# A change to a kernel

A Trainium2 kernel in raw Bass. Each change is traced through the code before it is run; then its result is given, and at the end why.

## The inputs

From the reference program:

~~~python
D_MODEL = 1024
BATCH = 1
SEQ = 256
DEPTH = 1
HG_HEADS = 8
HG_KEY_DIM = 128
HG_VAL_DIM = D_MODEL // HG_HEADS
HG_KEY = HG_HEADS * HG_KEY_DIM
HG_VAL = HG_HEADS * HG_VAL_DIM
HG_CHUNK = 64
SG_GROUPS = 8
SG_GROUP_DIM = 64
SG_WIDTH = SG_GROUPS * SG_GROUP_DIM
SG_CHUNK = 128
FFN_HIDDEN = ((8 * D_MODEL // 3 + 255) // 256) * 256
PLE_DIM = 256
EPS = 1e-6
IN_SPLITS = (HG_KEY, HG_KEY, HG_KEY, HG_VAL, HG_VAL, SG_WIDTH, SG_WIDTH, D_MODEL, D_MODEL)
N_IN = HG_KEY * 3 + HG_VAL * 2 + SG_WIDTH * 2 + D_MODEL * 2
HEAD_DIM_A = 64
N_HEADS_A = 8
WIDTH_A = N_HEADS_A * HEAD_DIM_A
DILATED_BRANCHES = ((128, 1), (512, 4), (2048, 16))
N_HEADS_B = 8
QK_NOPE_DIM = 64
QK_ROPE_DIM = 32
V_HEAD_DIM = 64
QK_HEAD_DIM_B = QK_NOPE_DIM + QK_ROPE_DIM
Q_LORA_RANK = 768
KV_LORA_RANK = 256
WIDTH_B = N_HEADS_B * V_HEAD_DIM
ROPE_THETA = 10000.0
MIX_WIDTH = WIDTH_A + WIDTH_B
D_FF = 4 * D_MODEL
REL_BUCKETS = 32
REL_MAX_DIST = 2048
Q_BLOCK = 128
IN_WIDTH = sum(IN_SPLITS_2)
def setup_inputs(seed=0):
    out = dict(first_inputs(seed))
    for name, value in second_inputs(seed + 1).items():
        if name != "x":
            out[name + "_2"] = value
    return out
def setup_inputs(seed=0):
    import zlib
    import numpy as np
    out = dict(_drawn_inputs(seed))
    spreads = {}
    factors = {'sg_ln_b': 5.306,
     'norm_mix_g_2': 5.322,
     'qnorm_a_g_2': 8.0,
     'knorm_a_g_2': 8.0,
     'cq_norm_g_2': 8.0,
     'ckv_norm_g_2': 8.0,
     'qnorm_b_g_2': 8.0,
     'knorm_b_g_2': 8.0,
     'norm_ffn_g_2': 5.669}
    for name, (base, spread) in spreads.items():
        noise = np.random.default_rng([zlib.crc32(name.encode()), seed]).standard_normal(out[name].shape)
        drawn = base * np.exp(spread * noise) if base else spread * noise
        out[name] = __import__('jax').numpy.asarray(drawn.astype(out[name].dtype))
    for name, factor in factors.items():
        out[name] = (out[name] * factor).astype(out[name].dtype)
    return out
~~~

## The kernel

This version passes the check below. Parts that the changes do not touch are left out, as marked.

~~~python
from contextlib import ExitStack
import numpy as np
import concourse.bass as bass
from concourse import mybir
F32 = mybir.dt.float32
F32R = mybir.dt.float32r
I32 = mybir.dt.int32
ALU = mybir.AluOpType
ACT = mybir.ActivationFunctionType
AX = mybir.AxisListType.X
P = 128
T = 256
# ... lines 13 to 15 left out
RING = 3
# ... lines 17 to 22 left out
U_ZV, U_ZU = 0, 2
# ... lines 24 to 27 left out
U_F1 = 43
PAIRS1 = FFN // 256
U_PG = U_F1 + 3 * PAIRS1
U_QA = U_PG + 4
U_KA, U_VA, U_CQ, U_CKV = U_QA + 2, U_QA + 4, U_QA + 6, U_QA + 9
U_KR, U_UK, U_UQ = U_QA + 10, U_QA + 11, U_QA + 12
U_WO = U_UQ + 3
U_F2 = U_WO + 4
PAIRS2 = FFN2 // 256
UNITS = U_F2 + 2 * PAIRS2
# ... lines 38 to 48 left out
def banks_of(u):
    if u in (U_WB, U_WB + 1, U_PLE) or U_UK <= u:
        return ()
    if U_F1 <= u < U_PG:
# ... lines 53 to 57 left out
    before, count = [], [0] * RING
# ... lines 59 to 64 left out
SIGNALS = {
    "sq": dict(n1=2, n3=4, n4=4, n5=4, n6=4),
    "st": dict(n1=1, o=1, n2=1, n3=1, n4=1, n5=1, sa=1, c=1, sb=1, n6=1),
    "rx": dict(n1=1, o=1, n2=1, n3=1, n4=1, n5=1, sa=1, c=1, sb=1, n6=1),
    "bc": dict(n1=1, o=4, n2=1, n3=1, n4=1, n5=1, sa=2, c=1, sb=4, n6=1),
    "bcs": dict(n1=1, n3=1, n4=1, n5=1, c=1, n6=1),
    "y": dict(a=2, m=4, n2=4, n4=4, c=4),
    "hi": dict(n1=4, a=2, b=2, m=4, p=1, n3=4, ff=4, n5=4, c=4, n6=4),
    "lo": dict(n1=4, a=2, b=2, m=4, p=1, n3=4, ff=4, n5=4, c=4, n6=4),
}
FOLDED = ("n1", "n2", "n3", "n4", "n5", "n6")
NORMS = ("n1", "n2", "n3", "n4", "n5", "c", "n6")
def z_index(u):
    return u - U_ZU if u < U_ZI else u - U_ZU - 4
def k_index(u):
    return (u - U_Q[0]) // 6 * 4 + (u - U_Q[0]) % 6 - 2
def before(kind, stage):
    stages = list(SIGNALS[kind])
    return sum(SIGNALS[kind][s] for s in stages[:stages.index(stage)])
def hgrn_schedule():
    steps = {}
    for g, first in enumerate((10, 18)):
        for lv in range(9):
            steps.setdefault(first + lv, []).append(("level", g, lv))
    for g, u in enumerate((20, 27)):
        steps.setdefault(u, []).append(("pv", g, 0))
# ... lines 91 to 94 left out
def build_blocks(nc, w, xT, pT, par, cst, lvl, sgw, sgb, lnr, rel, oneh, maskb, pos, out):
    scratch = nc.dram_tensor("bias_scratch", [HEADS, 512], F32, kind="Internal").ap()
    ctx = ExitStack()
    with ctx:
# ... lines 99 to 101 left out
        def sem(name):
            if name not in sems:
                sems[name] = ctx.enter_context(nc.semaphore(name))
            return sems[name]
# ... lines 106 to 108 left out
        xh = sb("xh", [P, 16, T], F32R)
        xl = sb("xl", [P, 16, T], F32R)
        x = sb("x", [P, DT, T])
        work = sb("work", [P, 88 * T])
# ... lines 113 to 154 left out
        mix, sq2, tmp2 = view(0, 8), view(8, 8), view(16, 8)
        sq3 = view(24, 8)
# ... lines 157 to 168 left out
        c8, sqc, yc = view(32, 8), view(48, 8), view(64, 8)
# ... lines 170 to 184 left out
        def _(sp):
# ... lines 186 to 191 left out
            with sp.Fori(1, UNITS // RING) as i:
# ... lines 193 to 203 left out
        def _(pool):
# ... lines 205 to 218 left out
            pool.wait_ge(sem("norm_stats"), before("st", "o") + 1)
# ... lines 220 to 240 left out
        def _(act):
            A = nc.scalar.activation
            def split_hi(u, slot=None, rounds=None):
# ... lines 244 to 248 left out
                A(whi[:, slot, :], raw[:, slot, :], ACT.Copy).then_inc(sem("hi_ready"), 1)
# ... lines 250 to 258 left out
            def split_x(name, y, dst, groups, n):
                for k in range(groups):
                    act.wait_ge(sem("act_y"), before("y", name) + n * (k + 1))
                    t = y.shape[1] // groups
                    A(xh[:, dst + k * t:dst + (k + 1) * t, :], y[:, k * t:(k + 1) * t, :], ACT.Copy)\
                        .then_inc(sem("act_hi"), 1)
            def gained_hi(name, gain, dst, k):
                for t in (2 * k, 2 * k + 1):
                    ins = A(xh[:, dst + t, :], x[:, t, :], ACT.Copy, scale=col(gain, t))
                ins.then_inc(sem("act_hi"), 1)
# ... lines 269 to 273 left out
            def bc_copy(name):
                act.wait_ge(sem("norm_bc"), before("bc", name) + 1)
                A(bcs[:, :], ps[7][:, T:2 * T], ACT.Copy).then_inc(sem("norm_bcs"), 1)
            for k in range(2):
                act.wait_ge(sem(("x_in", "x_in2")[k]), 16)
                A(sq1[:, 4 * k:4 * k + 4, :], x[:, 4 * k:4 * k + 4, :], ACT.Square).then_inc(sem("norm_sq"), 1)
            act.wait_ge(sem("par_in"), 16)
            split_hi(0)
            for k in range(4):
# ... lines 283 to 289 stand in the diff
            ahead(U_ZV + 1)
            filled(U_ZV + 1)
# ... lines 292 to 297 stand in the diff
                activated(u, zu[:, 2 * m:2 * m + 2, :], ACT.Gelu)
            steps = hgrn_schedule()
            def hgrn_act(kind, g, lv):
                H = G[g]
                if kind == "level" and lv in (0, 8):
                    act.wait_ge(sem(f"lv_mm{g}"), lv + 1)
                    for s in range(2):
                        cols = (s if lv == 0 else 1 - s) * P
                        A(H["S"][:, s, :, cols:cols + P], ps[3 + 2 * g + s][:, :].rearrange("p (h t) -> p h t", h=4),
                          ACT.Copy).then_inc(sem(f"lv_copy{g}"), 1)
                if kind == "pv":
                    act.wait_ge(sem(f"pv_mm{g}"), 1)
                    for s in range(2):
                        src = ps[3 + 2 * g + s][:, :].rearrange("p (h t) -> p h t", h=2)
                        A(H["q"][:, 2 * s:2 * s + 2, :], src, ACT.Copy)
                        A(sqo[g][:, 2 * s:2 * s + 2, :], src, ACT.Square).then_inc(sem(f"o_sq{g}"), 1)
            for u in range(4, 32):
                ahead(u)
                if u < U_ZI:
# ... lines 317 to 321 left out
                    else:
# ... lines 323 to 328 left out
                        for h in (2 * m, 2 * m + 1):
# ... lines 330 to 332 left out
                            ins = A(H["K"][part - 1][:, h, :], H["K"][part - 1][:, h, :], ACT.Copy, scale=lb[:, 2, c:c + 1])
                        ins.then_inc(sem("gates"), 1)
                elif u < U_GA:
                    if (u - U_ZI) % 2 == 1:
                        filled(u)
                        half = (u - U_ZI) // 2
                        for s in range(2):
                            evac(u - 1 + s, zi[:, s, half * 512:half * 512 + 512], ACT.Copy, scale=rtok[:, 0, s:s + 1])
# ... lines 341 to 346 left out
                if u == U_GB + 2:
                    split_x("a", afull, 8, 2, 1)
            filled(U_GB + 3)
            for k in range(2):
                A(xh[:, 2 * k:2 * k + 2, :], bout[:, 2 * k:2 * k + 2, :], ACT.Copy).then_inc(sem("act_hi"), 1)
            for u in range(U_WA, U_WOUT):
                ahead(u)
            split_x("m", merged, 8, 4, 1)
            for m in range(4):
# ... lines 356 to 358 left out
                A(sq2[:, 2 * m:2 * m + 2, :], two(ps[u % RING][:, :]), ACT.Square)
                for t in range(2):
                    ins = A(mix[:, 2 * m + t, :], ps[u % RING][:, t * T:(t + 1) * T], ACT.Copy, scale=col("mix_post", 2 * m + t))
                ins.then_inc(sem(f"evac{u % RING}"), 1)
                if m == 1:
                    act.wait_ge(sem("p_in"), 16)
                    A(xh[:, 6:8, :], pT_s, ACT.Copy).then_inc(sem("act_hi"), 1)
            for k in range(4):
                act.wait_ge(sem("n2_x"), k + 1)
                gained_hi("n3", "ffn_pre", 8, k)
                A(sq3[:, 2 * k:2 * k + 2, :], x[:, 2 * k:2 * k + 2, :], ACT.Square).then_inc(sem("norm_sq"), 1)
            ahead(U_PLE)
            filled(U_PLE)
            for b in range(4):
                A(plx[:, 2 * b:2 * b + 2, :], two(ps[3 + b][:, :]), ACT.Copy).then_inc(sem("ple_copy"), 1)
            def silu_pair(j):
                act.wait_ge(sem("gate_r"), j + 1)
                A(silu, silu, ACT.Silu).then_inc(sem("silu"), 1)
            def hidden_hi(j, hidden_name, tile, slot_h):
                act.wait_ge(sem(hidden_name + "_y"), j + 1)
                A(xh[:, tile:tile + 2, :], hid[slot_h], ACT.Copy).then_inc(sem(hidden_name + "_hi"), 1)
            def split_at(i, k):
                split_hi(6 * i + k, k % RING, 2 * i + k // RING)
            split_hi(U_F1 + RING)
            bc_copy("n3")
            split_hi(U_F1 + 1 + RING)
            silu_pair(0)
            hidden_hi(0, "hid", 0, 0)
            with act.Fori(0, (PAIRS1 - 1) // 2) as i:
                for c in range(2):
                    k = U_F1 + 2 + 3 * c
# ... lines 390 to 394 left out
            for b in range(4):
# ... lines 396 to 399 left out
                A(sq2[:, 2 * b:2 * b + 2, :], two(ps[3 + b][:, :]), ACT.Square).then_inc(sem("norm_sq"), 1)
            ahead(U_PG - 1)
            bc_copy("n4")
            for k in range(4):
                act.wait_ge(sem("ff_x"), k + 1)
                A(xh[:, 2 * k:2 * k + 2, :], x[:, 2 * k:2 * k + 2, :], ACT.Copy).then_inc(sem("act_hi"), 1)
            for m in range(4):
                u = U_PG + m
                ahead(u)
                if m:
                    act.wait_ge(sem("pg_x"), m)
                    gained_hi("n5", "mix2", 8, m - 1)
                    A(sq3[:, 2 * m - 2:2 * m, :], x[:, 2 * m - 2:2 * m, :], ACT.Square).then_inc(sem("norm_sq"), 1)
# ... lines 413 to 416 left out
            A(sq3[:, 6:8, :], x[:, 6:8, :], ACT.Square).then_inc(sem("norm_sq"), 1)
            for m in range(4):
                u = U_QA + m
                if m == 0:
                    ahead(u)
                    ahead(u + 1)
                    bc_copy("n5")
# ... lines 424 to 435 left out
            for s in range(2):
                evac(U_VA + s, va[:, s, :], ACT.Copy, scale=rtok[:, 4, s:s + 1])
# ... lines 438 to 450 left out
            def probs_copy(p):
                act.wait_ge(sem("head_tr"), p + 1)
                for hh in range(2):
                    A(probsT[:, 2 * (p % 2) + hh, :], ps[5 + hh][:, 0:384], ACT.Copy).then_inc(sem("head_trc"), 1)
            def heads_hi(p):
                act.wait_ge(sem("head_pv"), p + 1)
                A(out_a[:, p, :] if p < 4 else xh[:, 8 + p, :], ps[7][:, 0:T], ACT.Copy).then_inc(sem("head_mh"), 1)
            for m in range(4):
                u = U_CQ + m
                ahead(u)
                act.wait_ge(sem(f"evac{u % RING}"), FILLS[u][u % RING] + 1)
                A(sqc[:, 2 * m:2 * m + 2, :], c8[:, 2 * m:2 * m + 2, :], ACT.Square).then_inc(sem("c_sq"), 1)
                softmax_exp(m)
                if m >= 1:
                    probs_copy(m - 1)
                if m == 2:
# ... lines 467 to 474 stand in the diff
            act.wait_ge(sem("act_lo"), before("lo", "c") + 4)
            A(sqk[64:96, :, :], kr[64:96, 0:1, :].broadcast_to([32, HEADS, T]), ACT.Square).then_inc(sem("kr_sq"), 1)
# ... lines 477 to 483 stand in the diff
                    ahead(U_UK)
                head_pair_filled("uk", half, U_UK)
                b = (U_UK + half) % RING
                src = ps[b][0:64, :].rearrange("p (h t) -> p h t", h=2)
                hs = slice(2 * half, 2 * half + 2)
                A(sqk[0:64, hs, :], src, ACT.Square)
                A(kb[0:64, hs, :], src, ACT.Copy, scale=col("kb", 0, 0, 64)).then_inc(sem("uk_ev"), 1)
            heads_hi(3)
            act.wait_ge(sem("head_mh"), 4)
            A(xh[:, 8:12, :], out_a, ACT.Copy).then_inc(sem("out_a_hi"), 1)
            for n in range(3):
                ahead(U_UQ + n)
                for half in ((0,), (1,), (2, 3))[n]:
# ... lines 497 to 503 left out
                    A(qsw[64:96, hs, :], ps[b][96:128, :].rearrange("p (h t) -> p h t", h=2), ACT.Copy)
                    A(qb[0:96, hs, :], src, ACT.Copy, scale=col("qb", 0, 0, 96)).then_inc(sem("uq_ev"), 1)
# ... lines 506 to 508 left out
            for p in range(4):
                if p < 3:
                    softmax_exp(5 + p)
                probs_copy(4 + p)
                if p:
                    heads_hi(3 + p)
            heads_hi(7)
            for m in range(4):
# ... lines 517 to 519 left out
                gained_hi("n6", "ffn2", 0, m)
                A(sq3[:, 2 * m:2 * m + 2, :], x[:, 2 * m:2 * m + 2, :], ACT.Square).then_inc(sem("norm_sq"), 1)
            def relu_pair(j, u, bank):
                act.wait_ge(sem("unit_used"), u + 1)
                if not isinstance(j, int) or j >= 1:
                    act.wait_ge(sem("hid2_y"), j)
                A(silu, ps[bank][:, :], ACT.Relu).then_inc(sem("relu"), 1)
# ... lines 527 to 533 stand in the diff
                    split_at(i, k + RING)
                    relu_pair(3 * i + (1 + c), 6 * i + k, k % RING)
                    hidden_hi(3 * i + (1 + c), "hid2", 8 + 2 * ((1 + c) % 3), (1 + c) % 3)
                    split_at(i, k + 1 + RING)
            for j in range(PAIRS2 - 3, PAIRS2):
                u = U_F2 + 2 * j - 1
                ahead(u)
# ... lines 541 to 546 stand in the diff
            chained = [0]
            def count(ins):
                chained[0] += 1
                ins.then_inc(sem("dve_chain"), 1)
            def link(ins):
                count(ins)
                dve.wait_ge(sem("dve_chain"), chained[0])
# ... lines 554 to 574 left out
            def norm_factors(name, n, w=2):
                dve.wait_ge(sem("norm_stats"), before("st", name) + 1)
                V.tensor_scalar(eps_s[:, 0:w], ps[7][:, 0:w], EPS, None, ALU.add).then_inc(sem("eps_added"), 1)
                dve.wait_ge(sem("rtok"), n + 1)
                V.tensor_copy((rx if w == 2 else rxc)[:, :, :], rtok[:, n, 0:w].unsqueeze(2).broadcast_to([P, w, P])).then_inc(sem("norm_factors"), 1)
# ... lines 580 to 590 left out
            def gained_lo(name, gain, dst, k):
                dve.wait_ge(sem("act_hi"), before("hi", name) + k + 1)
                for t in (2 * k, 2 * k + 1):
                    ins = V.scalar_tensor_tensor(xl[:, dst + t, :], x[:, t, :], col(gain, t), xh[:, dst + t, :].bitcast(F32),
# ... lines 595 to 603 left out
            def split_x(name, y, dst, groups):
                for k in range(groups):
                    t = y.shape[1] // groups
                    dve.wait_ge(sem("act_hi"), before("hi", name) + k + 1)
                    V.tensor_tensor(xl[:, dst + k * t:dst + (k + 1) * t, :], y[:, k * t:(k + 1) * t, :],
                                    xh[:, dst + k * t:dst + (k + 1) * t, :].bitcast(F32), ALU.subtract)\
                        .then_inc(sem("act_lo"), 1)
            dve.wait_ge(sem("par_in"), 16)
            dve.wait_ge(sem("x_in"), 16)
            dve.wait_ge(sem("x_in2"), 16)
            split_lo(0)
            for k in range(4):
# ... lines 616 to 622 stand in the diff
            split_lo(2)
            dve.wait_ge(sem("gam_exp"), 1)
            link(V.reciprocal(lb[:, 0, :], lb[:, 1, :]))
# ... lines 626 to 631 stand in the diff
            bn = nt[:, 0, 0:12].rearrange("p (s n) -> p s n", s=2)
            mv = rs[:, 0:4].rearrange("p (s n) -> p s n", s=2)
            for s in range(2):
                evacuated(U_ZV + s)
                link(V.bn_stats(bn[:, s, :], zv[:, s, :]))
            for s in range(2):
                link(V.bn_aggr(mv[:, s, :], bn[:, s, :]))
# ... lines 639 to 691 left out
            for u in range(2, 32):
                if u < U_Q[0]:
                    scaled(u, zu[:, 2 * (u - U_ZU):2 * (u - U_ZU) + 2, :])
# ... lines 695 to 710 left out
                if u == U_ZU + 1:
                    dve.wait_ge(sem("sgb_in"), 16)
                if u == 5:
# ... lines 714 to 718 left out
                    activated(U_ZU + 1)
# ... lines 720 to 725 left out
                if u == U_GB:
                    dve.wait_ge(sem("norm_stats"), before("st", "o") + 1)
                    rsqrt(ps[7][:, 0:16], rs[:, 0:16], 16)
                    V.tensor_copy(rxo, rs[:, 0:16].unsqueeze(2).broadcast_to([P, 16, P])).then_inc(sem("norm_factors"), 1)
                if u == U_GB + 2:
                    for h in range(HEADS):
                        if h % 2 == 0:
                            dve.wait_ge(sem("norm_bc"), before("bc", "o") + h // 2 + 1)
# ... lines 734 to 736 left out
                    for k in range(2):
                        V.tensor_tensor(afull[:, 4 * k:4 * k + 4, :], afull[:, 4 * k:4 * k + 4, :],
                                        zg[:, 4 * k:4 * k + 4, :], ALU.mult).then_inc(sem("act_y"), 1)
                    split_x("a", afull, 8, 2)
            for k in range(2):
                dve.wait_ge(sem("act_hi"), before("hi", "b") + k + 1)
                V.tensor_tensor(xl[:, 2 * k:2 * k + 2, :], bout[:, 2 * k:2 * k + 2, :],
                                xh[:, 2 * k:2 * k + 2, :].bitcast(F32), ALU.subtract).then_inc(sem("act_lo"), 1)
            def merged_lo(k):
                dve.wait_ge(sem("act_hi"), before("hi", "m") + k + 1)
                V.tensor_tensor(xl[:, 8 + 2 * k:10 + 2 * k, :], merged[:, 2 * k:2 * k + 2, :],
                                xh[:, 8 + 2 * k:10 + 2 * k, :].bitcast(F32), ALU.subtract).then_inc(sem("act_lo"), 1)
# ... lines 749 to 755 left out
            for n in range(2):
# ... lines 757 to 762 left out
                for b in range(2):
                    t = slice(4 * n + 2 * b, 4 * n + 2 * b + 2)
                    link(V.tensor_tensor(mtmp[:, t, :], gb[:, t, :], two(ps[3 + 2 * n + b][:, :]), ALU.mult))
                    V.tensor_tensor(merged[:, t, :], mtmp[:, t, :], ga[:, t, :], ALU.add).then_inc(sem("act_y"), 1)
# ... lines 767 to 769 left out
            for m in range(4):
                ahead(U_WOUT + m)
                if m == 2:
                    dve.wait_ge(sem("act_hi"), before("hi", "p") + 1)
                    V.tensor_tensor(xl[:, 6:8, :], pT_s, xh[:, 6:8, :].bitcast(F32), ALU.subtract).then_inc(sem("act_lo"), 1)
            for k in range(4):
                evacuated(U_WOUT + k)
                fold_pair(sq2, k)
            norm_factors("n2", 1)
            dve.wait_ge(sem("norm_bc"), before("bc", "n2") + 1)
            fac = ps[7][:, T:2 * T].unsqueeze(1).broadcast_to([P, 2, T])
            for k in range(4):
                t = slice(2 * k, 2 * k + 2)
                V.tensor_tensor(tmp2[:, t, :], mix[:, t, :], fac, ALU.mult).then_inc(sem("act_y"), 1)
                dve.wait_ge(sem("act_y"), before("y", "n2") + k + 1)
                V.tensor_tensor(x[:, t, :], x[:, t, :], tmp2[:, t, :], ALU.add).then_inc(sem("n2_x"), 1)
                if k:
                    gained_lo("n3", "ffn_pre", 8, k - 1)
            gained_lo("n3", "ffn_pre", 8, 3)
            ahead(U_PLE)
            def gate_scaled(j, u, bank):
# ... lines 791 to 793 left out
                V.tensor_tensor(two(silu), two(ps[bank][:, :]), factors_by_tile(2), ALU.mult).then_inc(sem("gate_r"), 1)
            def hidden(j, slot_h, u_up, bank):
                dve.wait_ge(sem("silu"), j + 1)
                if not isinstance(j, int) or j >= 1:
                    dve.wait_ge(sem("hid_y"), j)
# ... lines 799 to 803 left out
                V.tensor_tensor(hid[slot_h], two(gated), two(ps[bank][:, :]), ALU.mult).then_inc(sem("hid_y"), 1)
            def hidden_lo(j, slot_h, hidden_name, base):
                dve.wait_ge(sem(hidden_name + "_hi"), j + 1)
                V.tensor_tensor(xl[:, base + 2 * slot_h:base + 2 * slot_h + 2, :], hid[slot_h],
                                xh[:, base + 2 * slot_h:base + 2 * slot_h + 2, :].bitcast(F32), ALU.subtract)\
                    .then_inc(sem(hidden_name + "_lo"), 1)
            split_lo(U_F1 + RING)
            dve.wait_ge(sem("norm_sq"), before("sq", "n3") + 4)
            fold(sq3)
            norm_factors("n3", 2)
            split_lo(U_F1 + 1 + RING)
            dve.wait_ge(sem("norm_bcs"), before("bcs", "n3") + 1)
            gate_scaled(0, U_F1, U_F1 % RING)
            hidden(0, 0, U_F1 + 1, (U_F1 + 1) % RING)
            hidden_lo(0, 0, "hid", 0)
            with dve.Fori(0, (PAIRS1 - 1) // 2) as i:
                for c in range(2):
                    j = 2 * i + (1 + c)
                    u = 6 * i + (U_F1 + 2 + 3 * c)
                    s0 = (U_F1 + 2) % RING
# ... lines 824 to 829 left out
            def x_lo(k):
                dve.wait_ge(sem("act_hi"), before("hi", "ff") + k + 1)
                V.tensor_tensor(xl[:, 2 * k:2 * k + 2, :], x[:, 2 * k:2 * k + 2, :], xh[:, 2 * k:2 * k + 2, :].bitcast(F32),
                                ALU.subtract).then_inc(sem("act_lo"), 1)
            ahead(U_PG - 1)
            for k in range(4):
                dve.wait_ge(sem("norm_sq"), before("sq", "n4") + k + 1)
                fold_pair(sq2, k)
            norm_factors("n4", 3)
            dve.wait_ge(sem("norm_bcs"), before("bcs", "n4") + 1)
            for k in range(4):
# ... lines 841 to 845 left out
                ins.then_inc(sem("act_y"), 1)
                dve.wait_ge(sem("act_y"), before("y", "n4") + k + 1)
# ... lines 848 to 875 left out
            ahead(U_QA)
            dve.wait_ge(sem("norm_sq"), before("sq", "n5") + 4)
            fold(sq3)
            norm_factors("n5", 4)
            ahead(U_QA + 1)
            def head_factors(name, width, kx):
                dve.wait_ge(sem("norm_stats"), before("st", name) + 1)
# ... lines 883 to 885 left out
                V.tensor_scalar(r3[:, :, 0:8], r3[:, :, 0:8], float(np.float32(1.0 / np.sqrt(width))), None, ALU.mult)\
                    .then_inc(sem("norm_factors"), 1)
# ... lines 888 to 890 left out
                    dve.wait_ge(sem("head_tr"), p - 1)
# ... lines 892 to 907 left out
            def normalise(p):
                dve.wait_ge(sem("head_exp"), 4 * p + 4)
                link(V.reciprocal(smx[:, p % 2, 0, :], smx[:, p % 2, 2, :]))
                for hh in range(2):
                    L = probs[:, 2 * (p % 2) + hh, :]
                    V.tensor_scalar(L[:, 0:P], L[:, 0:P], smx[:, p % 2, 0, 2 * hh:2 * hh + 1], None, ALU.mult).then_inc(sem("head_p"), 1)
                    V.tensor_scalar(L[:, P:384], L[:, P:384], smx[:, p % 2, 0, 2 * hh + 1:2 * hh + 2], None, ALU.mult).then_inc(sem("head_p"), 1)
            def heads_lo(p):
                dve.wait_ge(sem("head_mh"), p + 1)
                V.tensor_tensor(xl[:, 8 + p, :], ps[7][:, 0:T], xh[:, 8 + p, :].bitcast(F32), ALU.subtract)\
# ... lines 918 to 924 left out
            for m in range(4):
                scaled(U_QA + m, (qa if m < 2 else ka)[:, 2 * (m % 2):2 * (m % 2) + 2, :])
                if m >= 2:
                    ahead(U_QA + m)
# ... lines 929 to 948 left out
            for b in range(2):
                dve.wait_ge(sem("norm_bc"), before("bc", "sa") + b + 1)
# ... lines 951 to 957 left out
            dve.wait_ge(sem("bias_in"), 16)
            for m in range(4):
                scaled(U_CQ + m, c8[:, 2 * m:2 * m + 2, :])
                if m == 3:
                    norm_factors("c", 5, 4)
                logits_row(m)
# ... lines 964 to 969 stand in the diff
                ins = V.scalar_tensor_tensor(yc[:, k, :], c8[:, k, :], gain, bcs2[:, k // 6, :], ALU.mult, ALU.mult)
                if k % 2:
                    ins.then_inc(sem("act_y"), 1)
# ... lines 973 to 979 stand in the diff
            V.tensor_tensor(k_, ps[0][64:96, 0:T], bcs[64:96, :], ALU.mult).then_inc(sem("evac0"), 1)
            ahead(U_KR)
            dve.wait_ge(sem("kr_sq"), 1)
            link(V.scalar_tensor_tensor(k_, k_, col("kb", 0, 64, 96), cosk[64:96, 0, :], ALU.mult, ALU.mult))
            link(V.tensor_tensor(s_, s_, sink[64:96, 0, :], ALU.mult))
            link(V.tensor_tensor(k_, k_, s_, ALU.add))
            ahead(U_UK)
            dve.wait_ge(sem("out_a_hi"), 1)
            V.tensor_tensor(xl[:, 8:12, :], out_a, xh[:, 8:12, :].bitcast(F32), ALU.subtract).then_inc(sem("out_a_lo"), 1)
# ... lines 989 to 1005 left out
            for b in range(4):
                dve.wait_ge(sem("norm_bc"), before("bc", "sb") + b + 1)
# ... lines 1008 to 1022 left out
            for p in range(4):
                if p < 3:
                    logits_row(5 + p)
                normalise(4 + p)
# ... lines 1027 to 1029 left out
            for m, bank in enumerate((0, 1, 5, 6)):
# ... lines 1031 to 1033 left out
                if m:
                    gained_lo("n6", "ffn2", 0, m - 1)
                if m == 1:
                    ahead(U_WO + 2)
            gained_lo("n6", "ffn2", 0, 3)
            ahead(U_WO + 3)
            def relu_square(j, slot_h, slot):
                dve.wait_ge(sem("relu"), j + 1)
                if not isinstance(j, int) or j >= 1:
                    dve.wait_ge(sem("hid2_lo"), j)
                V.tensor_tensor(hid[slot_h], two(silu),
                                two(ps[slot][:, :]), ALU.mult).then_inc(sem("hid2_y"), 1)
            split_lo(U_F2 + RING)
            relu_square(0, 0, U_F2 % RING)
# ... lines 1048 to 1054 stand in the diff
                    s0 = (U_F2 + 1 + 2 * c) % RING
                    j = 3 * i + (1 + c)
                    split_lo(u0 + RING, s0)
                    relu_square(j, (1 + c) % 3, s0)
                    hidden_lo(j, (1 + c) % 3, "hid2", 8)
                    split_lo(u0 + 1 + RING, (s0 + 1) % RING)
            for j in range(PAIRS2 - 3, PAIRS2):
                u0 = U_F2 + 2 * j - 1
                ahead(u0)
# ... lines 1064 to 1069 stand in the diff
            for b in range(4):
                if b < 3:
                    dve.wait_ge(sem("out_bank"), b + 1)
                else:
                    dve.wait_ge(sem("unit_used"), UNITS)
                link(V.tensor_tensor(tmp2[:, 2 * b:2 * b + 2, :], two(ps[3 + b][:, :]), factors_by_tile(2), ALU.mult))
                V.tensor_tensor(x[:, 2 * b:2 * b + 2, :], x[:, 2 * b:2 * b + 2, :], tmp2[:, 2 * b:2 * b + 2, :],
                                ALU.add).then_inc(sem("out_ready"), 1)
        @block.tensor
        def _(pe):
            mm = nc.tensor.matmul
            def mm3(out, slot, at, tile, start, stop, width=P, skip=False):
                hi = whi[:, slot, at:at + width]
                mm(out, hi, xh[:, tile, :], start=start, stop=False, skip_group_check=skip)
                mm(out, hi, xl[:, tile, :], start=False, stop=False, skip_group_check=skip)
                return mm(out, wlo[:, slot, at:at + width], xh[:, tile, :], start=False, stop=stop, skip_group_check=skip)
# ... lines 1086 to 1102 left out
            def two_tiles(u, base, x_name=None):
                arrived(u)
                bank_free(u, u % RING)
                for m in range(2):
                    for k in range(8):
                        if x_name and m == 0 and k % 4 == 0:
                            pe.wait_ge(sem("act_lo"), before("lo", x_name) + k // 4 + 1)
                        last = mm3(ps[u % RING][:, m * T:(m + 1) * T], u % RING, (8 * m + k) * P, base + k, k == 0, k == 7)
                used(last)
            def token_major(u0, base, x_name=None, between=None):
                for n in range(2):
                    u = u0 + n
                    arrived(u)
                    if n == 0:
                        for s in range(2):
                            bank_free(u0 + s, (u0 + s) % RING)
                    for s in range(2):
                        o = ps[(u0 + s) % RING][:, :]
                        for k in range(4):
                            t = base + 4 * n + k
                            if x_name and s == 0 and k % 2 == 0:
                                pe.wait_ge(sem("act_lo"), before("lo", x_name) + 2 * n + k // 2 + 1)
                            xs = slice(s * P, (s + 1) * P)
                            wc = slice(512 * k, 512 * k + 512)
                            first, end = n == 0 and k == 0, n == 1 and k == 3
                            mm(o, xh[:, t, xs], whi[:, u % RING, wc], start=first, stop=False)
                            mm(o, xl[:, t, xs], whi[:, u % RING, wc], start=False, stop=False)
                            last = mm(o, xh[:, t, xs], wlo[:, u % RING, wc], start=False, stop=end)
                    used(last)
                    if between and n == 0:
                        between()
            def norm_stats(name, sq):
                pe.wait_ge(sem("folded"), list(FOLDED).index(name) + 1)
                for s in range(2):
                    last = mm(ps[7][:, s:s + 1], sq[:, 0, s * P:(s + 1) * P], mean_col(MEAN_D), start=True, stop=True)
                last.then_inc(sem("norm_stats"), 1)
            def norm_bc(name):
                pe.wait_ge(sem("norm_factors"), before("rx", name) + 1)
                for s in range(2):
# ... lines 1142 to 1150 stand in the diff
                pe.wait_ge(sem("vn"), 2)
                for j in (2 * b, 2 * b + 1):
                    for s in range(2):
                        for e in range(2):
                            g = 2 * j + e
                            c = (j % 2) * T + s * P
                            last = mm(ps[3 + b][64 * e:64 * e + 64, c:c + P], vn[:, s, g * 64:g * 64 + 64],
                                      sgw_s[:, g, :], start=True, stop=True)
                last.then_inc(sem("sg_mm"), 1)
            def hgrn_pe(kind, g, lv):
# ... lines 1161 to 1192 left out
                if kind == "pv":
# ... lines 1194 to 1200 left out
                                        pe.wait_ge(sem(f"evac{v % RING}"), FILLS[v][v % RING] + 1)
                            last = mm(ps[3 + 2 * g + h // 2][:, (h % 2) * T:(h % 2 + 1) * T],
                                      zi[:, s, hh * P:(hh + 1) * P], H["S"][:, s, h, :], start=s == 0, stop=s == 1)
                    last.then_inc(sem(f"pv_mm{g}"), 1)
            for u in range(U_ZU, U_WA):
                if U_ZI <= u < U_GA:
                    if (u - U_ZI) % 2 == 0:
# ... lines 1208 to 1213 stand in the diff
                for step in steps.get(u, ()):
                    hgrn_pe(*step)
                if u == U_GB:
                    for g in range(2):
                        pe.wait_ge(sem(f"o_sq{g}"), 2)
                    for h in range(HEADS):
                        for s in range(2):
                            last = mm(ps[7][:, 2 * h + s:2 * h + s + 1], sqo[h // 4][:, h % 4, s * P:(s + 1) * P],
                                      mean_col(MEAN_HEAD), start=True, stop=True)
                    last.then_inc(sem("norm_stats"), 1)
                if u == U_GB + 1:
                    pe.wait_ge(sem("norm_factors"), before("rx", "o") + 1)
                    for h in range(HEADS):
# ... lines 1227 to 1229 left out
                        if h % 2:
                            last.then_inc(sem("norm_bc"), 1)
            for m in range(4):
                two_tiles(U_WA + m, 8, "a" if m == 0 else None)
# ... lines 1234 to 1236 left out
                if n == 0:
                    pe.wait_ge(sem("act_lo"), before("lo", "b") + 2)
                for m in range(4):
                    for k in range(4):
                        last = mm3(ps[3 + 2 * n + m // 2][:, (m % 2) * T:(m % 2 + 1) * T], u % RING, (4 * m + k) * P, k,
                                   k == 0, k == 3)
                used(last)
# ... lines 1244 to 1257 stand in the diff
                    for m in (2 * b, 2 * b + 1):
                        for kk in range(2):
                            last = mm3(ps[3 + b][:, (m % 2) * T:(m % 2 + 1) * T], slot, (8 * kk + m) * P, base + kk,
                                       False, kk == 1, skip=True)
                    if b < 3:
                        last.then_inc(sem(signal), 1)
                    else:
                        used(last)
            def down(slot, base, first):
                for kk in range(2):
                    for m in range(DT):
                        start = first and kk == 0 and m % 2 == 0
                        last = mm3(ps[3 + m // 2][:, (m % 2) * T:(m % 2 + 1) * T], slot, (8 * kk + m) * P, base + kk,
                                   start, False, skip=True)
                return last
            def pair_tiles(u, slot, base):
                for m in range(2):
                    for k in range(8):
# ... lines 1276 to 1291 stand in the diff
                if first:
                    pe.wait_ge(sem("ple_copy"), 4)
                used(down((s0 + 2) % RING, 2 * c, first))
            for c in range(2):
                ffn1_step(1 + c, U_F1 + 2 + 3 * c, c, c == 0)
            with pe.Fori(1, (PAIRS1 - 1) // 2) as i:
                for c in range(2):
                    ffn1_step(2 * i + (1 + c), 6 * i + (U_F1 + 2 + 3 * c), c, False)
# ... lines 1300 to 1302 left out
            norm_stats("n4", sq2)
            norm_bc("n4")
            for m in range(4):
                if m == 0:
                    first_unit(U_PG, 0, "ff")
                else:
                    two_tiles(U_PG + m, 0)
# ... lines 1310 to 1314 left out
            def latent_stats():
                pe.wait_ge(sem("c_sq"), 4)
                pe.wait_ge(sem("head_mh"), 1)
# ... lines 1318 to 1322 left out
                last.then_inc(sem("norm_stats"), 1)
            def latent_bc():
                pe.wait_ge(sem("norm_factors"), before("rx", "c") + 1)
                for c in range(4):
                    last = mm(ps[7][:, c * P:(c + 1) * P], rxc[:, c, :], ident, start=True, stop=True)
                last.then_inc(sem("norm_bc"), 1)
            def dilated_stats():
                pe.wait_ge(sem("qk_sq"), 4)
                for s in range(2):
                    for j in range(8):
                        c = 2 * j
                        last = mm(ps[7][:, 16 * s:16 * s + 16], sqA[:, j, s * P:(s + 1) * P],
# ... lines 1335 to 1344 stand in the diff
            for j in range(4):
                for s in range(2):
                    last = mm(ps[3 + j // 2][:, (j % 2) * T + s * P:(j % 2) * T + (s + 1) * P], kxA[:, s, j * P:(j + 1) * P],
                              ident, start=True, stop=True)
                if j % 2:
                    last.then_inc(sem("norm_bc"), 1)
            def qk(p):
# ... lines 1352 to 1371 left out
                    pe.wait_ge(sem("head_trc"), 2 * p)
# ... lines 1373 to 1376 left out
                last.then_inc(sem("head_tr"), 1)
            def pv(p):
                v = va if p < 4 else vb
                pe.wait_ge(sem("head_trc"), 2 * p + 2)
                if p > 4:
                    pe.wait_ge(sem("head_ml"), p - 4)
                elif p:
                    pe.wait_ge(sem("head_mh"), p)
                for hh in range(2):
                    h = 2 * (p % 4) + hh
                    o = ps[7][64 * hh:64 * hh + 64, :]
                    PT = probsT[:, 2 * (p % 2) + hh, :]
                    hv = slice(64 * h, 64 * h + 64)
                    mm(o[:, 0:P], v[:, 0, hv], PT[:, 0:P], start=True, stop=True)
                    mm(o[:, P:T], v[:, 0, hv], PT[:, P:T], start=True, stop=False)
                    last = mm(o[:, P:T], v[:, 1, hv], PT[:, T:384], start=False, stop=True)
                last.then_inc(sem("head_pv"), 1)
            for m in range(4):
                two_tiles(U_CQ + m, 8)
# ... lines 1396 to 1400 left out
                if m == 2:
                    pv(0)
            u = U_KR
            arrived(u)
            for b in range(RING):
                bank_free(u, b)
            for k in range(8):
                last = mm3(ps[0][:, 0:T], u % RING, k * P, 8 + k, k == 0, k == 7)
            last.then_inc(sem("kr_mm"), 1)
            latent_bc()
# ... lines 1411 to 1416 stand in the diff
                        pe.wait_ge(sem("act_lo"), before("lo", "c") + 4)
                    xs = slice(s * P, (s + 1) * P)
                    wc = slice(1024 + 512 * k, 1536 + 512 * k)
                    mm(ps[1 + s][:, :], xh[:, 6 + k, xs], whi[:, u % RING, wc], start=k == 0, stop=False)
# ... lines 1421 to 1427 stand in the diff
                if h % 2 == 0 and h // 2 < 3:
                    pe.wait_ge(sem(f"evac{b}"), FILLS[U_UK][b])
                if h == 6:
                    pe.wait_ge(sem("uk_ev"), 1)
                for k in range(2):
                    last = mm3(ps[b][:, (h % 2) * T:(h % 2 + 1) * T], U_UK % RING, (2 * h + k) * P, 6 + k, k == 0, k == 1)
# ... lines 1434 to 1436 left out
            pv(3)
# ... lines 1438 to 1453 left out
            pe.wait_ge(sem("head_mh"), 4)
# ... lines 1455 to 1458 left out
            last.then_inc(sem("norm_stats"), 1)
# ... lines 1460 to 1468 left out
            pe.wait_ge(sem("norm_factors"), before("rx", "sb") + 1)
            for h in range(HEADS):
# ... lines 1471 to 1475 left out
                if h % 2:
                    last.then_inc(sem("norm_bc"), 1)
# ... lines 1478 to 1489 left out
            for p in range(4):
# ... lines 1491 to 1493 left out
                if p:
                    pv(3 + p)
                if p >= 2:
                    wo_part(p - 2)
            pv(7)
            wo_part(2)
            used(wo_part(3))
            wo_half(U_WO + 3, 12, (5, 6))
            first_unit(U_F2, 0, "n6")
            def ffn2_step(j, u, s, base, first):
                pe.wait_ge(sem("lo_ready"), u + 1)
                used(pair_tiles(u, s, 0))
# ... lines 1506 to 1519 stand in the diff
def _tiles(v):
    return v.reshape(-1, P).T
def _channel_blocks(m):
    k, n = m.shape[0] // P, m.shape[1] // P
    return m.reshape(k, P, n, P).transpose(1, 2, 0, 3).reshape(P, n * k, P)
def _row_blocks(m):
# ... lines 1526 to 1530 left out
def _weights(a):
# ... lines 1532 to 1557 left out
    for j in range(PAIRS2):
# ... lines 1559 to 1561 left out
    parts.append(_row_blocks(ff2[256 * (PAIRS2 - 1):]))
# ... lines 1563 to 1625 left out
~~~

## The check

Each version is built for the chip and then run in the instruction-level simulator with its race detector on. The run must end, and the outputs must be finite and agree with the reference within bounds. A version can fail by a data race, a semaphore race, a deadlock, NaN or inf, wrong values, a read of memory that it has not written, or a refusal by the build. The simulator fills memory that was never written with NaN and refuses most reads of bytes that still belong to an earlier tile.

## Change 1, to the kernel above

~~~diff
--- before.py
+++ after.py
@@ -283,7 +283,6 @@
                 gained_hi("n1", "mix_pre", 0, k)
             split_hi(1)
             split_hi(2)
-            bc_copy("n1")
             act.wait_ge(sem("gam_sub"), 1)
             A(lb[:, 1, :], lb[:, 0, :], ACT.Exp).then_inc(sem("gam_exp"), 1)
             ahead(U_ZV)
@@ -292,6 +291,7 @@
             act.wait_ge(sem("rtok"), 1)
             for s in range(2):
                 evac(U_ZV + s, zv[:, s, :], ACT.Gelu, scale=rtok[:, 0, s:s + 1])
+            bc_copy("n1")
             for m in range(2):
                 u = U_ZU + m
                 ahead(u)
@@ -467,8 +467,12 @@
                     heads_hi(0)
             act.wait_ge(sem("norm_bc"), before("bc", "c") + 1)
             A(bcs2[:, :, :], two(ps[7][:, :]), ACT.Copy).then_inc(sem("norm_bcs"), 1)
-            split_x("c", yc, 0, 4, 1)
-            heads_hi(1)
+            for k in range(4):
+                act.wait_ge(sem("act_y"), before("y", "c") + k + 1)
+                A(xh[:, 2 * k:2 * k + 2, :], yc[:, 2 * k:2 * k + 2, :], ACT.Copy).then_inc(sem("act_hi"), 1)
+                if k == 0:
+                    heads_hi(1)
+                    probs_copy(3)
             u = U_KR
             ahead(u)
             act.wait_ge(sem("evac0"), FILLS[u][0] + 1)
@@ -477,7 +481,6 @@
             filled(u)
             evac(u, vb[:, 0, :], ACT.Copy, b=1)
             evac(u, vb[:, 1, :], ACT.Copy, b=2)
-            probs_copy(3)
             heads_hi(2)
             for half in range(4):
                 if half == 3:
@@ -527,7 +530,6 @@
             split_hi(U_F2 + RING)
             relu_pair(0, U_F2, U_F2 % RING)
             hidden_hi(0, "hid2", 8, 0)
-            bc_copy("n6")
             with act.Fori(0, (PAIRS2 - 1) // 3 - 1) as i:
                 for c in range(3):
                     k = U_F2 + 1 + 2 * c
@@ -541,6 +543,7 @@
                 relu_pair(j, u, u % RING)
                 hidden_hi(j, "hid2", 8 + 2 * (j % 3), j % 3)
                 ahead(u + 1)
+            bc_copy("n6")
         @block.vector
         def _(dve):
             V = nc.vector
@@ -616,7 +619,6 @@
                 gained_lo("n1", "mix_pre", 0, k)
             dve.wait_ge(sem("norm_sq"), 2)
             fold(sq1)
-            norm_factors("n1", 0)
             split_lo(1)
             gam = par_s[:, PAR["gamma"]:PAR["gamma"] + 16]
             V.tensor_tensor(lb[:, 0, :], gam, gam, ALU.subtract).then_inc(sem("gam_sub"), 1)
@@ -626,6 +628,7 @@
             link(V.tensor_tensor(lb[:, 1, :], lb[:, 1, :], lb[:, 0, :], ALU.mult))
             link(V.tensor_tensor(lb[:, 0, :], lb[:, 1, :], lb[:, 1, :], ALU.subtract))
             V.tensor_scalar(lb[:, 2, :], lb[:, 0, :], -1.0, 1.0, ALU.mult, ALU.add).then_inc(sem("lb"), 1)
+            norm_factors("n1", 0)
             ahead(0)
             ahead(1)
             dve.wait_ge(sem("sg_in"), 16)
@@ -964,6 +967,7 @@
                 if m:
                     normalise(m - 1)
                 ahead(U_CQ + m)
+            normalise(3)
             dve.wait_ge(sem("norm_bcs"), before("bcs", "c") + 1)
             for k in range(DT):
                 gain = col("cq", k) if k < 6 else col("ckv", k - 6)
@@ -973,7 +977,6 @@
                 else:
                     count(ins)
             split_x("c", yc, 0, 4)
-            normalise(3)
             dve.wait_ge(sem("kr_mm"), 1)
             k_, s_ = kr[64:96, 0, :], krs[64:96, 0, :]
             link(V.tensor_tensor(s_, ps[0][96:128, 0:T], bcs[96:128, :], ALU.mult))
@@ -1048,7 +1051,6 @@
             hidden_lo(0, 0, "hid2", 8)
             dve.wait_ge(sem("norm_sq"), before("sq", "n6") + 4)
             fold(sq3)
-            norm_factors("n6", 6)
             with dve.Fori(0, (PAIRS2 - 1) // 3 - 1) as i:
                 for c in range(3):
                     u0 = 6 * i + (U_F2 + 1 + 2 * c)
@@ -1064,6 +1066,8 @@
                 relu_square(j, j % 3, u0 % RING)
                 hidden_lo(j, j % 3, "hid2", 8)
                 ahead(u0 + 1)
+                if j == PAIRS2 - 3:
+                    norm_factors("n6", 6)
             dve.wait_ge(sem("norm_bcs"), before("bcs", "n6") + 1)
             link(V.tensor_tensor(bcs[:, :], bcs[:, :], bcs[:, :], ALU.mult))
             dve.wait_ge(sem("wo_x"), 8)
@@ -1142,9 +1146,8 @@
                     last = mm(ps[7][:, T + s * P:T + (s + 1) * P], rx[:, s, :], ident, start=True, stop=True)
                 last.then_inc(sem("norm_bc"), 1)
             pe.wait_ge(sem("cst_in"), 16)
+            token_major(U_ZV, 0, "n1")
             norm_stats("n1", sq1)
-            token_major(U_ZV, 0, "n1")
-            norm_bc("n1")
             steps = hgrn_schedule()
             def spatial_mix(b):
                 pe.wait_ge(sem("sgw_in"), 16)
@@ -1208,6 +1211,8 @@
                         token_major(u, 0)
                 else:
                     two_tiles(u, 0)
+                if u == U_ZU:
+                    norm_bc("n1")
                 if u == U_Q[0]:
                     spatial_mix(0)
                     spatial_mix(1)
@@ -1244,14 +1249,14 @@
             first_unit(U_WOUT, 8, "m")
             for m in range(1, 4):
                 two_tiles(U_WOUT + m, 8)
-            norm_stats("n2", sq2)
             arrived(U_PLE)
             pe.wait_ge(sem("act_lo"), before("lo", "p") + 1)
             for m in range(DT):
                 for k in range(2):
                     last = mm3(ps[3 + m // 2][:, (m % 2) * T:(m % 2 + 1) * T], U_PLE % RING, (2 * m + k) * P, 6 + k, k == 0, k == 1)
-                if m == 2:
-                    norm_bc("n2")
+                if m == 3:
+                    norm_stats("n2", sq2)
+            norm_bc("n2")
             used(last)
             def last_down(slot, base, signal):
                 for b in range(4):
@@ -1276,16 +1281,20 @@
                         last = mm3(ps[slot][:, m * T:(m + 1) * T], slot, (8 * m + k) * P, base + k, k == 0, k == 7)
                 return last
             first_unit(U_F1, 8, "n3")
+            two_tiles(U_F1 + 1, 8)
             norm_stats("n3", sq3)
-            two_tiles(U_F1 + 1, 8)
-            norm_bc("n3")
             s0 = (U_F1 + 2) % RING
             def ffn1_step(j, u, c, first):
                 pe.wait_ge(sem("lo_ready"), u + 1)
-                pe.wait_ge(sem("gate_r"), j)
+                if not first:
+                    pe.wait_ge(sem("gate_r"), j)
                 used(pair_tiles(u, s0, 8))
                 pe.wait_ge(sem("lo_ready"), u + 2)
-                pe.wait_ge(sem("hid_y"), j)
+                if first:
+                    norm_bc("n3")
+                    pe.wait_ge(sem("gate_r"), 1)
+                else:
+                    pe.wait_ge(sem("hid_y"), j)
                 used(pair_tiles(u + 1, (s0 + 1) % RING, 8))
                 pe.wait_ge(sem("lo_ready"), u + 3)
                 pe.wait_ge(sem("hid_lo"), j)
@@ -1335,10 +1344,10 @@
                                   cst_s[:, C_Z64 + 16 - c:C_Z64 + 32 - c], start=j == 0, stop=j == 7)
                 last.then_inc(sem("norm_stats"), 1)
             first_unit(U_QA, 8, "n5")
+            two_tiles(U_QA + 1, 8)
             norm_stats("n5", sq3)
-            two_tiles(U_QA + 1, 8)
+            two_tiles(U_KA, 8)
             norm_bc("n5")
-            two_tiles(U_KA, 8)
             two_tiles(U_KA + 1, 8)
             token_major(U_VA, 8, between=dilated_stats)
             pe.wait_ge(sem("norm_factors"), before("rx", "sa") + 1)
@@ -1411,6 +1420,7 @@
             turn(3)
             pe.wait_ge(sem("norm_bcs"), before("bcs", "c") + 1)
             pv(1)
+            pv(2)
             for s in range(2):
                 for k in range(2):
                     if s == 0 and k == 0:
@@ -1421,7 +1431,6 @@
                     mm(ps[1 + s][:, :], xl[:, 6 + k, xs], whi[:, u % RING, wc], start=False, stop=False)
                     last = mm(ps[1 + s][:, :], xh[:, 6 + k, xs], wlo[:, u % RING, wc], start=False, stop=k == 1)
             used(last)
-            pv(2)
             arrived(U_UK)
             for h in range(HEADS):
                 b = (U_UK + h // 2) % RING
@@ -1506,14 +1515,17 @@
                 pe.wait_ge(sem("lo_ready"), u + 2)
                 pe.wait_ge(sem("hid2_lo"), j)
                 used(down((s + 1) % RING, base, first))
-            norm_stats("n6", sq3)
             for j in range(1, 4):
                 ffn2_step(j, U_F2 + 2 * j - 1, (U_F2 + 2 * j - 1) % RING, 8 + 2 * ((j - 1) % 3), j == 1)
-                if j == 1:
-                    norm_bc("n6")
-            with pe.Fori(1, (PAIRS2 - 1) // 3) as i:
+            with pe.Fori(1, (PAIRS2 - 1) // 3 - 1) as i:
                 for c in range(3):
                     ffn2_step(3 * i + (1 + c), 6 * i + (U_F2 + 1 + 2 * c), (U_F2 + 1 + 2 * c) % RING, 8 + 2 * c, False)
+            for j in range(PAIRS2 - 3, PAIRS2):
+                ffn2_step(j, U_F2 + 2 * j - 1, (U_F2 + 2 * j - 1) % RING, 8 + 2 * ((j - 1) % 3), False)
+                if j == PAIRS2 - 3:
+                    norm_stats("n6", sq3)
+                if j == PAIRS2 - 2:
+                    norm_bc("n6")
             arrived(UNITS - 1)
             pe.wait_ge(sem("hid2_lo"), PAIRS2)
             last_down((UNITS - 1) % RING, 8 + 2 * ((PAIRS2 - 1) % 3), "out_bank")
~~~

### Trace

1. Hunks in order.
 - ACT: `bc_copy("n1")` moves below the two U_ZV evacuations.
 - ACT: `split_x("c")` is unrolled; `heads_hi(1)` and `probs_copy(3)` move inside k == 0 (xh, out_a, probsT, ps[5..7]).
 - ACT: `bc_copy("n6")` moves to the end.
 - DVE: `norm_factors("n1")` goes below the gate-bound work; `normalise(3)` goes above the `yc` loop; `norm_factors("n6")` goes into the last three pairs.
 - PE: the n1, n2, n3, n5 and n6 statistics and broadcasts move later (ps[7]); `ffn1_step` gets other waits when `first`; `pv(2)` precedes the vb matmuls; the ffn2 loop is split.

2. n1: is there a cycle? PE runs `token_major(U_ZV, 0, "n1")`, which needs the low halves of units 0 and 1. DVE issues `split_lo(0)`, `split_lo(1)` and `split_lo(2)` before `norm_factors`, so none of these depends on the statistics. DVE's `gam_exp` wait is met by ACT after `gam_sub`, and ACT no longer stands in `bc_copy` before that. ACT then waits `rtok` 1 and evacuates banks 0 and 1. PE fills bank 2 with unit 2 and runs `norm_bc("n1")`, whose factors come from DVE alone. Unit 3 returns to bank 0, which ACT evacuates before its `bc_copy`. No cycle.

3. n1: does a write overtake sq1 or bcs? ACT's first later work writes follow `act.wait_ge(sem("rtok"), 1)`, which follows the statistics through `eps_added`; DVE writes only lb in between. The consumer `scaled(U_ZU, ...)` reads bcs; the lines around it that hold its wait are left out. The count of `norm_bcs` for n1 is unchanged.

4. n2: `norm_stats` runs after m == 3 of U_PLE, `norm_bc` after m == 7. The PLE matmuls write ps[3..6], the statistics ps[7]. `used(last)` stands after `norm_bc`; does it mark the wrong matmul? `norm_bc` has its own local `last`, so the outer one is still the m == 7 matmul, and its increment fires on that. The DVE fold needs only the U_WOUT evacuations, and PLE's input `act_lo` for "p" is issued by DVE at m == 2, before the folds. Closed.

5. n3, banks. U_F1 = 43; FFN_HIDDEN = 2816, so PAIRS1 = 11. Unit 43 uses bank 1, unit 44 bank 2. Step 1: s0 = 45 % 3 = 0, gate in bank 0, up in bank 1. The first trip drops `gate_r` before bank 0. Is bank 0 still occupied? Its last user is among the U_WOUT units; DVE passes `evacuated(U_WOUT + k)` for all four before the n3 low halves that `first_unit(U_F1, 8, "n3")` awaits. It is free.

6. n3, bank 1: the up matmul now waits `gate_r` 1 where it had waited `hid_y` 1. Bank 1 holds gate 0, read by `gate_scaled(0, U_F1, U_F1 % RING)`, which increments `gate_r`. `hidden(0, ...)` reads bank (U_F1 + 1) % 3 = 2, not written here. So `gate_r` suffices. For j = 2, first is False: `gate_r` 2 frees bank 0 and `hid_y` 2 frees bank 1, as it must.

7. n3, cycle: ACT does `split_hi(46)`, `bc_copy("n3")`, `split_hi(47)`. PE reaches `norm_bc` after waiting `lo_ready` u + 2 = 47, that is units through 46. DVE does `split_lo(46)` before `norm_factors("n3")`, and ACT `split_hi(46)` precedes its `bc_copy`. Slot 46 needs unit 43 used, done. Then PE waits `gate_r` 1: DVE first does `split_lo(47)`, whose high half ACT makes after the broadcast, slot freed by unit 44. No cycle.

8. n5: U_QA = 80. PE now does units 80 and 81, statistics, unit 82, broadcast. Unit 82 uses bank 1 and needs low half 82. DVE's `ahead(U_QA)` precedes `norm_factors("n5")` and, by the pattern of `split_lo(U_F1 + RING)`, prepares 83; 82 comes earlier in that sequence. The bodies of `ahead` and `bank_free` are left out. Unit 83 goes to bank 2, whose evacuation by `scaled(U_QA)` follows the n5 broadcast, now before it in PE order. Closed.

9. Latent section. PE: `latent_bc`, `turn(3)`, `norm_bcs` wait, `pv(1)`, `pv(2)`, vb matmuls. `turn(3)` needs `normalise(3)`, which DVE now does before waiting `norm_bcs`; its `head_exp` 16 comes from `softmax_exp(3)` in ACT's finished loop. `pv(2)` waits `head_mh` 2, from `heads_hi(1)` on ACT, reached after one `act_y` of "c"; DVE's yc loop needs only `norm_bcs`. vb then waits four `act_lo`; ACT's k = 1..3 copies need no vb result. No cycle.

10. probsT reuse: `probs_copy(3)` writes rows 2 and 3, which `pv(1)` reads. ACT's preceding `heads_hi(1)` waits `head_pv` 2, so `pv(1)` is complete. `pv(2)` reads rows 0 and 1. ps[7] is rewritten by `pv(2)` only after `head_mh` 2, so the bank collision named by the Trainium skill's PSUM page is excluded. `pv(3)` waits `head_trc` 8 and `head_mh` 3, both still produced. The `dve_chain` count stays in DVE program order.

11. n6, indices: D_FF = 4096, PAIRS2 = 16. ACT and DVE loop i = 0..3, j = 1..12, then 13..15. PE does 1..3, i = 1..3 for 4..12, then 13..15. For j = 13, base 8 + 2 * (12 % 3) = 8, and hidden 12 sits at 12 % 3 = 0. The final base is 8 + 2 * (15 % 3) = 8. Consistent, all 15 steps covered once.

12. n6, cycle and lifetime: PE's statistics after step 13 need only `folded`. DVE's `norm_factors` follows `hidden_lo(13)`, so step 14's `hid2_lo` 14 is met without it. `norm_bc` after step 14 needs the factors; step 15 needs `hid2_lo` 15, done by DVE's j = 14 after them. ACT copies last, DVE then waits `norm_bcs`. sq3 must survive ffn2: hid[0] was already written before `fold(sq3)`, so it is separate; the other hid views are left out. The relu path does not read bcs, since scaling is applied at the end by `factors_by_tile`.

13. No printed fault emerges. The riskiest new access is the early `pair_tiles(u + 1, (s0 + 1) % RING, 8)` into bank 1, closed by `pe.wait_ge(sem("gate_r"), 1)`. Remaining doubt lies in left-out waits and views. The forecast is a pass.

Verdict before the run: it passes the check (chance of passing: 82 in 100).

### Result

The version passed the check.

## Why change 1 passed

A near version failed with a data race:

~~~text
RaceCondition: Single-core race (core 0)
READ(work) without proper synchronization with prior op WRITE(work) which is Activation instruction #316, but this READ is only synchronized with Activation instructions through #315.
Prior Instruction I-726 : ACT Activation wait:S[head_tr]>=4 out=[dt.float32@work_set+11008:[[22528, 128], [1, 384]]] in=[dt.float32@ps5_set:[[512, 128], [1, 384]], 0, 1, 0] func=ActivationFunctionType.Copy  update:S[head_trc]++1
[cut]
~~~

From that version to this one:

~~~diff
--- before.py
+++ after.py
@@ -468,5 +468,4 @@
             act.wait_ge(sem("norm_bc"), before("bc", "c") + 1)
             A(bcs2[:, :, :], two(ps[7][:, :]), ACT.Copy).then_inc(sem("norm_bcs"), 1)
-            probs_copy(3)
             for k in range(4):
                 act.wait_ge(sem("act_y"), before("y", "c") + k + 1)
@@ -474,4 +473,5 @@
                 if k == 0:
                     heads_hi(1)
+                    probs_copy(3)
             u = U_KR
             ahead(u)
~~~

The change could most easily have broken at `probs_copy(3)`. It writes `probsT` rows 2 and 3 (2 * (3 % 2), plus 0 and 1), and `pv(1)` reads those two rows.

In the passing version `heads_hi(1)` stands directly before it on ACT and begins with `act.wait_ge(sem("head_pv"), p + 1)`, here 2. That increment sits on the last matmul of `pv(1)`. The Trainium skill's TensorE page says matmuls complete in program order, and its PSUM page calls the ScalarE queue strict FIFO. So the rows are overwritten only after `pv(1)` has read them. The kernel before the change also issued `heads_hi(1)` first.

The near version put `probs_copy(3)` directly after the `bcs2` copy. It then waited only on `head_tr` 4, which `turn(3)` meets before `pv(1)` on PE. Before `pv(1)` reads, PE waits `norm_bcs`, `head_trc` 4 and `head_mh` 1, none of which covers that write. The message fits: Activation #316 waits `S[head_tr]>=4`, writes `work` and increments `head_trc`, while the reader is ordered only through #315, likely the `bcs2` copy. The message does not print the reader; it is likely `pv(1)`. The rule is the code's: row pair p % 2 may be refilled only after its earlier reader has signalled.

On a chip. No chip run of this version is shown, and a pass in the simulator leaves that open.

The trace in hindsight. Step 10 decided it: `heads_hi(1)` waits `head_pv` 2 before `probs_copy(3)`, and the near version's race is what that order prevents. Step 9 rightly closed the cycle around the same move.

Step 3 is false in "DVE writes only lb in between": `split_lo(1)` and `split_lo(2)` also stand between `fold(sq1)` and the moved `norm_factors("n1", 0)`. Step 2 is too strong in "whose factors come from DVE alone": `norm_factors` signals `eps_added` and then waits `rtok` before it writes `rx`, and the lines that answer with `rtok` are left out.

Step 8 guessed that `ahead(U_QA)` prepares unit 83. Steps 3, 5 and 12 lean on left-out wait bodies or views. The pass settles those doubts for the simulator. Step 13 ranked the bank 1 matmul as riskiest, though the near version broke at `probsT`.

To carry over. When a refill of a two-deep buffer is moved on one engine, check that the wait on the previous reader's completion still stands before it. A wait that only shows the new source data is ready does not protect the old rows.
